# A change to a kernel

A Trainium2 kernel in raw Bass. Each change is traced through the code before it is run; then its result is given, and at the end why.

## The inputs

From the reference program:

~~~python
D_MODEL = 1024
BATCH = 1
SEQ = 1024
DEPTH = 1
DEC_BATCH = 8
DEC_SEQ = 1
PAST_LEN = 2048
PAGE_SIZE = 128
FFN_DIM = 2816
RWKV_HEADS = 8
RWKV_HEAD = 64
RWKV_DIM = RWKV_HEADS * RWKV_HEAD
DECAY_LORA = 64
ICLR_LORA = 64
GATE_LORA = 128
RWKV_PROJ = 3 * RWKV_DIM + DECAY_LORA + ICLR_LORA + GATE_LORA
LNX_EPS = 64e-5
MLA_HEADS = 8
QK_NOPE = 64
QK_ROPE = 32
V_HEAD = 64
Q_LORA = 768
KV_LORA = 256
CACHE_W = KV_LORA + QK_ROPE
MLA_SCALE = (QK_NOPE + QK_ROPE) ** -0.5
ROPE_BASE = 10000.0
Q_BLOCK = 128
MEM_TOKENS = 256
MEM_HEADS = 4
MEM_HEAD_DIM = 128
MEM_DIM = MEM_HEADS * MEM_HEAD_DIM
N_BRANCH = 3
IN_PROJ = RWKV_PROJ + Q_LORA + KV_LORA + QK_ROPE + MEM_DIM + N_BRANCH * D_MODEL
IN_SPLITS = (RWKV_PROJ,
             RWKV_PROJ + Q_LORA,
             RWKV_PROJ + Q_LORA + KV_LORA,
             RWKV_PROJ + Q_LORA + KV_LORA + QK_ROPE,
             RWKV_PROJ + Q_LORA + KV_LORA + QK_ROPE + MEM_DIM)
RMS_EPS = 1e-6
PAGE_POOL_SPARE = 4
~~~

The reference program's inputs, by name, type and shape:

~~~text
x_prompt: float32 [1, 1024, 1024]
x_sample: float32 [8, 1, 1024]
cache_mla: float32 [1, 160, 128, 288]
state_rwkv: float32 [1, 8, 8, 64, 64]
state_shift: float32 [1, 8, 1792]
cache_mem_k: float32 [1, 8, 256, 4, 128]
cache_mem_v: float32 [1, 8, 256, 4, 128]
page_table: int32 [8, 16]
mem_prompt: float32 [1, 256, 1024]
ffn1_pre: float32 [1, 1024]
ffn1_post: float32 [1, 1024]
ffn1_gate: float32 [1, 1024, 2816]
ffn1_up: float32 [1, 1024, 2816]
ffn1_down: float32 [1, 2816, 1024]
mix_pre: float32 [1, 1024]
mix_post: float32 [1, 1024]
w_in: float32 [1, 1024, 6432]
rwkv_mu: float32 [1, 1792]
rwkv_w0: float32 [1, 512]
rwkv_w2: float32 [1, 64, 512]
rwkv_a0: float32 [1, 512]
rwkv_a2: float32 [1, 64, 512]
rwkv_g2: float32 [1, 128, 512]
rwkv_k_k: float32 [1, 512]
rwkv_k_a: float32 [1, 512]
rwkv_r_k: float32 [1, 8, 64]
rwkv_lnx_g: float32 [1, 512]
rwkv_lnx_b: float32 [1, 512]
rwkv_w_o: float32 [1, 512, 1024]
mla_q_norm: float32 [1, 768]
mla_w_qb: float32 [1, 768, 768]
mla_kv_norm: float32 [1, 256]
mla_w_uk: float32 [1, 256, 8, 64]
mla_w_uv: float32 [1, 256, 8, 64]
mla_w_o: float32 [1, 512, 1024]
mem_norm: float32 [1, 1024]
mem_w_k: float32 [1, 1024, 512]
mem_w_v: float32 [1, 1024, 512]
mem_w_o: float32 [1, 512, 1024]
w_out: float32 [1, 1024, 1024]
ffn2_pre: float32 [1, 1024]
ffn2_post: float32 [1, 1024]
ffn2_gate: float32 [1, 1024, 2816]
ffn2_up: float32 [1, 1024, 2816]
ffn2_down: float32 [1, 2816, 1024]
~~~

## The kernel

This version passes the check below. Parts that the changes do not touch are left out, as marked.

~~~python
import numpy as np
import concourse.bass as bass
from concourse import mybir
from contextlib import ExitStack
F32 = mybir.dt.float32
ALU = mybir.AluOpType
ACT = mybir.ActivationFunctionType
AX = mybir.AxisListType
P = 128
D = 1024
DT = D // P
SEQ = 1024
DEC = 8
T = SEQ + DEC
NT = 3
TG = T // NT
FFN = 2816
FT = FFN // P
RMS_EPS = 1e-6
class Count:
    def __init__(self, k, name):
        self.sem = k.nc.alloc_semaphore(name=name)
        k.semaphores.append(self.sem)
        self.n = 0
    def up(self, instruction, by=1):
        instruction.then_inc(self.sem, by)
        self.n += by
        return self.n
# ... lines 29 to 32 left out
        before, k.semaphores = k.semaphores, []
# ... lines 34 to 54 left out
def load_x(k):
# ... lines 56 to 61 left out
    bank = [k.ps[s][:, :].rearrange("p (f t) -> p f t", f=4) for s in range(4)]
# ... lines 63 to 113 left out
def store_y(k, src):
# ... lines 115 to 120 left out
    bank = [k.ps[s][:, :].rearrange("p (f t) -> p f t", f=4) for s in range(4)]
# ... lines 122 to 182 left out
    def __init__(self, k, name, src, n, cols, half=1.0):
        self.k, self.src, self.n, self.cols, self.half = k, src, n, cols, half
# ... lines 185 to 190 left out
        self.act_s = Steps(k, name + "_squares", [("sq", f) for f in range(n)] + ["root"])
        self.dve_s = Steps(k, name + "_pairs", [("pair", i) for i in range(n // 2)] + ["sum", "inverse"])
        self.pe_s = Steps(k, name + "_sums", list(range(n // 2)) + ["spread"])
        self.chain = Count(k, name + "_inverse_chain")
    def columns(self, op):
        ins = op(self.k.rms_col[:, 0:self.full], self.sums[:, 0:self.full, :])
# ... lines 197 to 217 left out
        ins = self.columns(lambda out, x: self.k.nc.vector.reciprocal(out, out))
# ... lines 219 to 238 left out
def rms_norm(k, name, src, n, gain, dst=None, residual=None, half=1.0, cols=T, to_src=False, fetch=None):
# ... lines 240 to 246 left out
    with nc.Block() as block:
# ... lines 248 to 257 left out
        def add(eng, f):
            return eng.tensor_tensor(to[:, f, :], out[:, f, :], residual[:, f, :], ALU.add)
# ... lines 260 to 281 left out
def project(k, name, x, kt, w_dram, col0, n, out):
# ... lines 283 to 287 left out
    src = w_dram.rearrange("(f p) n -> p f n", p=P)
    def load(sp, s, i):
        sp.dma_start(w[:, s], src[:, :, bass.ds(col0 + i * P, P)]).then_inc(landed[s].sem, 16)
    with nc.Block() as block:
# ... lines 292 to 313 left out
        def _(act):
            act.sem_inc(stored.sem, 2 * NT)
# ... lines 316 to 323 left out
class Steps:
    def __init__(self, k, name, steps, primed=False):
        self.sem = k.nc.alloc_semaphore(name=name)
        k.semaphores.append(self.sem)
        self.steps, self.per, self.primed, self.at = list(steps), len(steps), primed, 0
    def prime(self, eng):
        eng.sem_inc(self.sem, self.per)
    def done(self, ins, step):
        assert self.steps[self.at % self.per] == step, (self.steps[self.at % self.per], step)
        self.at += 1
        ins.then_inc(self.sem, 1)
    def wait(self, eng, step, it=0, before=0):
        n = self.steps.index(step) + 1 + self.per * (int(self.primed) - before)
        eng.wait_ge(self.sem, it * self.per + n)
RH, RN = 8, 64
RD = RH * RN
RT = RD // P
RPROJ = 3 * RD + 64 + 64 + 128
RPT = RPROJ // P
CH = 64
# ... lines 344 to 355 left out
def rwkv_vectors(k):
# ... lines 357 to 364 left out
    pe_s = Steps(k, "vec_products", [(m, j) for j in J for m in "za"] + [("sum", j) for j in J])
    act_s = Steps(k, "vec_functions", ["tanh", "gate"] + [(m, j) for j in J for m in "sa"] +
                  [("root", j) for j in J] + [(m, j) for j in J for m in ("up", "down", "prev")])
    dve_s = Steps(k, "vec_elementwise", [(m, j) for j in J for m in ("sq",)] +
                  [("kn", j) for j in J] + [(m, j) for j in J for m in ("cum", "scaled")])
    chain = Count(k, "vec_chain")
# ... lines 371 to 375 left out
    with nc.Block() as block:
# ... lines 377 to 382 left out
        def _(pe):
# ... lines 384 to 398 left out
            act_s.wait(pe, ("a", RT - 1))
            for j in J:
                dve_s.wait(pe, ("sq", j))
# ... lines 402 to 433 left out
        def _(dve):
            def link(ins):
                chain.up(ins)
                dve.wait_ge(chain.sem, chain.n)
# ... lines 438 to 440 left out
                dve_s.done(nc.vector.tensor_tensor(k.A[:, 4 + j], kn[:, j], kn[:, j], ALU.mult), ("sq", j))
# ... lines 442 to 451 left out
            dve_s.wait(dve, ("kn", RT - 1))
            for j in J:
# ... lines 454 to 460 left out
                link(nc.vector.tensor_copy(k.chunk_decay[:, :, j],
                                           up.rearrange("p (c t) -> p c t", t=CH)[:, :, CH - 1]))
                act_s.wait(dve, ("down", j))
                link(nc.vector.tensor_tensor(kk_[:, j, 0:SEQ], kk_[:, j, 0:SEQ], down, ALU.mult))
                link(nc.vector.tensor_tensor(a_[:, j, 0:SEQ], a_[:, j, 0:SEQ], down, ALU.mult))
                act_s.wait(dve, ("prev", j))
                dve_s.done(nc.vector.scalar_tensor_tensor(out=kn[:, j, 0:SEQ], in0=kn[:, j, 0:SEQ], scalar=-1.0,
                                                          in1=prev, op0=ALU.mult, op1=ALU.mult), ("scaled", j))
# ... lines 469 to 592 stand in the diff
                    if s == 1:
                        dve_s.wait(pe, ("state", 0), it)
# ... lines 595 to 683 stand in the diff
    names = "rwkvab"
    srcs = [k.C[:, 8:12], k.C[:, 0:4], k.C[:, 12:16], k.C[:, 16:20], k.A[:, 0:4], k.C[:, 4:8]]
    W = k.W[:, :, :].rearrange("p s c -> p (s c)")
    S = W[:, 0:2048].rearrange("p (i j) -> p i j", j=RN)
    tmp = W[:, 2048:4096].rearrange("p (i j) -> p i j", j=RN)
    rows = k.rwflat[0:DEC, 0:6 * RD].rearrange("p (m c) -> p m c", m=6)
# ... lines 690 to 695 left out
    turned = Count(k, "vectors_turned")
# ... lines 697 to 700 left out
    chain = Count(k, "step_chain")
# ... lines 702 to 709 left out
    state = k.io["state_rwkv"][0].rearrange("b h (x i) j -> (b h x) i j", x=2)
    state_out = k.io["wkv_sample"][0].rearrange("b h (x i) j -> (b h x) i j", x=2)
    with nc.Block() as block:
        @block.sync
        def _(sp):
            sp.dma_start(S, state).then_inc(state_landed.sem, 16)
            sp.wait_ge(copied.sem, 6)
            sp.dma_start(rows2, rows).then_inc(put.sem, 16)
# ... lines 718 to 727 left out
            sp.dma_start(state_out, S).then_inc(stored.sem, 16)
# ... lines 729 to 734 left out
        def _(pe):
            for m in range(6):
# ... lines 737 to 740 left out
                ins.then_inc(turned.sem, 1)
# ... lines 742 to 753 left out
        def _(act):
            nc.scalar.activation(srcs[1][:, :, SEQ:T], srcs[1][:, :, SEQ:T], ACT.Exp, scale=-DECAY)\
                .then_inc(decayed.sem, 1)
            for m in range(6):
                act.wait_ge(turned.sem, m + 1)
                nc.scalar.activation(rows[:, m], k.ps[m][0:DEC, :], ACT.Copy).then_inc(copied.sem, 1)
# ... lines 760 to 766 left out
        def _(dve):
            def link(ins):
                chain.up(ins)
                dve.wait_ge(chain.sem, chain.n)
# ... lines 771 to 782 left out
            nc.vector.tensor_tensor(S, S, tmp, ALU.add).then_inc(stepped.sem, 1)
            dve.wait_ge(stepped.sem, 1)
            link(nc.vector.tensor_tensor(tmp, S, over_rows(0), ALU.mult))
            nc.vector.tensor_reduce(o, tmp, AX.X, ALU.add).then_inc(stepped.sem, 1)
@stage
def rwkv_finish(k):
# ... lines 789 to 792 left out
    pe_s = Steps(k, "fin_sums", [(m, j) for j in J for m in ("mean", "bonus", "var", "g")])
    act_s = Steps(k, "fin_functions", [(m, j) for j in J for m in ("root", "g")])
    dve_s = Steps(k, "fin_elementwise", [(m, j) for j in J for m in ("rk", "centred", "done")])
    chain = Count(k, "fin_chain")
# ... lines 797 to 800 left out
    with nc.Block() as block:
# ... lines 802 to 842 left out
        def _(dve):
            def link(ins):
                chain.up(ins)
                dve.wait_ge(chain.sem, chain.n)
            for j in J:
# ... lines 848 to 850 left out
                for g in G:
                    nc.vector.scalar_tensor_tensor(out=o[:, j, grp(g)], in0=k.ps[g][:, 0:TG], scalar=-1.0 / RN,
                                                   in1=o[:, j, grp(g)], op0=ALU.mult, op1=ALU.add)\
                        .then_inc(chain.sem, 1)
                chain.n += NT
                dve.wait_ge(chain.sem, chain.n)
                dve_s.done(nc.vector.tensor_tensor(square, o[:, j], o[:, j], ALU.mult), ("centred", j))
                pe_s.wait(dve, ("bonus", j))
                for g in G:
                    nc.vector.tensor_tensor(out[:, j, grp(g)], k.ps[3 + g][:, 0:TG], v[:, j, grp(g)], ALU.mult)\
                        .then_inc(chain.sem, 1)
                chain.n += NT
                act_s.wait(dve, ("root", j))
                dve.wait_ge(chain.sem, chain.n)
# ... lines 865 to 870 left out
                dve_s.done(nc.vector.tensor_tensor(out[:, j], out[:, j], k.gbuf[:, :], ALU.mult), ("done", j))
# ... lines 872 to 913 left out
def ffn_core(k, name, w_gate, w_up, w_down):
# ... lines 915 to 917 left out
    U = ("gu0", "gu1", "down")
# ... lines 919 to 925 left out
    pe_s = Steps(k, name + "_products", gu_steps + dn_steps, primed=True)
# ... lines 927 to 929 left out
    act_s = Steps(k, name + "_functions", steps_of(("sig", "hi")), primed=True)
    dve_s = Steps(k, name + "_sums", steps_of(("silu", "h", "lo")) + dn_steps, primed=True)
    first = Count(k, name + "_first_weights_high")
# ... lines 933 to 937 left out
    def load(sp, u, i):
# ... lines 939 to 1076 left out
class SplitWeights:
    def __init__(self, k, name, src, n):
        self.k, self.src, self.n = k, src, n
# ... lines 1080 to 1084 left out
    def load(self, sp, s, i):
# ... lines 1086 to 1111 left out
        ins = k.nc.tensor.matmul(out, parts[:, a, cols], k.XR[:, b, f, grp(g)],
                                 start=first and n == 0, stop=last and n == 2)
# ... lines 1114 to 1117 left out
    src = w_dram.rearrange("(f p) n -> p f n", p=P)
# ... lines 1119 to 1171 left out
def rwkv_project(k):
    nc = k.nc
    n = RPT
    src = k.io["w_in"][0].rearrange("(f p) n -> p f n", p=P)
# ... lines 1176 to 1182 left out
    chain = Count(k, "rwkv_mix_chain")
# ... lines 1184 to 1187 left out
    rows = k.C[0:DEC + 1, 16:18, :].rearrange("p a t -> p (a t)")[:, 0:RPROJ]
    rows_out = k.A[0:DEC + 1, 0:2, :].rearrange("p a t -> p (a t)")[:, 0:RPROJ]
    before = k.sq[:, 1, 0:RPT * DEC].rearrange("p (j b) -> p j b", b=DEC)
# ... lines 1191 to 1193 left out
    with nc.Block() as block:
# ... lines 1195 to 1229 left out
        def _(act):
# ... lines 1231 to 1246 left out
            for q in range(4):
                act.wait_ge(rows_ready.sem, q + 1)
                wide = min(4 * P, RPROJ - 4 * q * P)
# ... lines 1250 to 1300 left out
NOPE, ROPE, VH = 64, 32, 64
# ... lines 1302 to 1309 left out
MTOK = MEM // P
# ... lines 1311 to 1327 left out
    pe_s = Steps(k, "pe_products", ["key", "swap"] + [("rows", i) for i in range(NQ + 1)])
    act_s = Steps(k, "pe_copies", ["w", "key"] + [("rows", i) for i in range(NQ + 1)])
    dve_s = Steps(k, "pe_rotated", ["w", "cos", "sin", "key"])
# ... lines 1331 to 1404 left out
def prompt_attention(k, name, mla):
# ... lines 1406 to 1413 left out
    wide = VH if mla else P
# ... lines 1415 to 1426 left out
    blocks = [n // P for n in keys]
# ... lines 1428 to 1434 left out
    pe_s = Steps(k, name + "_products", [(s, x) for s in S2 for x in head_steps + (["swap"] if mla else []) + order],
                 primed=True)
    act_s = Steps(k, name + "_functions",
                  [(s, x) for s in S2 for x in head_steps + [y for y in order for y in
                   ([("exp", y[1])] if y[0] == "S" else [("T", y[1])] if y[0] == "T" else [("O", y[1])])]],
                  primed=True)
    dve_s = Steps(k, name + "_softmax",
                  [(s, x) for s in S2 for x in ["q"] + [(m, i) for i in range(nq) for m in ("max", "prob")]],
                  primed=True)
    pool_s = Steps(k, name + "_operands", [(x, s) for s in S2 for x in ("high", "low", "kv")]) if not mla else None
    chain = Count(k, name + "_chain")
    links = [0]
    per_chain = 2 * ((1 if mla else 0) + 2 * nq)
    with nc.Block() as block:
# ... lines 1449 to 1485 left out
        def _(pe):
            def settled():
                pe.sem_inc(k.settled.sem, 1)
            pe_s.prime(pe)
            with pe.Fori(0, heads // 2) as it:
                for s in S2:
# ... lines 1492 to 1528 left out
                    for m, i in order:
                        if m == "S":
# ... lines 1531 to 1536 left out
                            for b in range((keys[i] + 511) // 512):
                                n = min(512, keys[i] - 512 * b)
                                last = mla and b == (keys[i] - 1) // 512
# ... lines 1540 to 1553 left out
                        else:
# ... lines 1555 to 1557 left out
                            lo = VH * s if mla else 0
# ... lines 1559 to 1565 left out
        def _(act):
            act_s.prime(act)
            with act.Fori(0, heads // 2) as it:
                for s in S2:
# ... lines 1570 to 1581 left out
                    for m, i in order:
# ... lines 1583 to 1591 left out
                        else:
                            pe_s.wait(act, (s, ("O", i)), it)
                            lo = VH * s if mla else 0
                            at = bass.ds(it, 1) if mla else bass.ds(it * 2 + s, 1)
# ... lines 1596 to 1636 left out
def decode_attention(k):
# ... lines 1638 to 1645 left out
    turned = [k.ps[0:3], k.ps[3:6]]
# ... lines 1647 to 1653 left out
    rs = misc[:, 432:440]
# ... lines 1655 to 1675 left out
    pe_s = Steps(k, "dec_products", order, primed=True)
    act_s = Steps(k, "dec_copies", act_order, primed=True)
    dve_s = Steps(k, "dec_softmax", dve_order, primed=True)
    chain = Count(k, "dec_chain")
# ... lines 1680 to 1689 left out
    def pages(eng, it, s, part):
# ... lines 1691 to 1693 left out
        with eng.Fori(0, NPAGE // 4) as pair:
            at = []
# ... lines 1696 to 1702 left out
    with nc.Block() as block:
# ... lines 1704 to 1719 left out
        def _(pe):
            def settled():
                pe.sem_inc(k.settled.sem, 1)
# ... lines 1723 to 1800 left out
            for h in range(MH_):
                lo = (h % 2) * VH
# ... lines 1803 to 1814 left out
        def _(act):
            for j in range(4):
                set_pe.wait(act, ("wukT", j))
                dst = k.W[0:NOPE, 0, 512 * j:512 * (j + 1)]
# ... lines 1819 to 1889 left out
def memory_keys(k, gain):
# ... lines 1891 to 1895 left out
    rows = [k.C[:, 10, 0:MTOK * 512].rearrange("p (t c) -> p t c", t=MTOK), k.memV]
# ... lines 1897 to 1899 left out
    pe_s = Steps(k, "mem_turned", range(4))
    act_s = Steps(k, "mem_copied", range(4))
# ... lines 1902 to 1930 left out
    pe_s = Steps(k, "mem_multiplied", [(m, t) for m in range(2) for t in range(MTOK)] + ["kT0", "kT1"])
    act_s = Steps(k, "mem_rows", [(m, t) for m in range(2) for t in range(MTOK)] + ["kT0", "kT1"])
# ... lines 1933 to 1967 left out
def decode_memory(k):
# ... lines 1969 to 1977 left out
    rs = k.W[:, 1, 132:164]
    pe_s = Steps(k, "dm_products", ["q", "mT", "mB", "sum"] + [("o", b) for b in B8])
    act_s = Steps(k, "dm_copies", ["q", "exp"])
    dve_s = Steps(k, "dm_softmax", [("s", b) for b in B8] + ["mx", "diag", "sub", "rs", "out"])
# ... lines 1982 to 1984 left out
    chain = Count(k, "dm_chain")
    def rows(src, b):
        return src[0, b].rearrange("(t p) h c -> p t (h c)", p=P)
    with nc.Block() as block:
        @block.sync
        def _(sp):
# ... lines 1991 to 1998 left out
            for b in range(2, DEC):
                dve_s.wait(sp, ("s", b - 2))
                sp.dma_start(keys[b % 2], rows(k.io["cache_mem_k"], b)).then_inc(klanded[b % 2].sem, 16)
            for b in range(2, DEC):
                pe_s.wait(sp, ("o", b - 2))
                sp.dma_start(vals[b % 2], rows(k.io["cache_mem_v"], b)).then_inc(vlanded[b % 2].sem, 16)
# ... lines 2005 to 2030 left out
        def _(dve):
            def link(ins):
                chain.up(ins)
                dve.wait_ge(chain.sem, chain.n)
# ... lines 2035 to 2057 left out
            dve_s.wait(dve, "rs")
# ... lines 2059 to 2063 left out
def merge(k):
# ... lines 2065 to 2075 left out
    pe_s = Steps(k, "merge_products", steps, primed=True)
    act_s = Steps(k, "merge_functions", work, primed=True)
    dve_s = Steps(k, "merge_sums", [x for m in work for x in ([m] if m[0] == "w" or m[0] == 0 else [("mult",) + m, m])],
                  primed=True)
    first = Count(k, "merge_first_weights_high")
# ... lines 2081 to 2092 left out
    with nc.Block() as block:
        @block.sync
        def _(sp):
# ... lines 2096 to 2100 left out
            def refill(j, last):
                for b in B3:
                    if b:
                        dve_s.wait(sp, ("w", b), j)
                        sp.sem_inc(k.settled.sem, 1)
                        load_gate(sp, b, j + 1)
                    pe_s.wait(sp, (b, NT - 1), j)
                    sp.sem_inc(k.settled.sem, 1)
                    load_out(sp, b, j + 1)
                if not last:
                    dve_s.wait(sp, ("w", 0), j)
                    sp.sem_inc(k.settled.sem, 1)
# ... lines 2113 to 2117 left out
        def _(pe):
            pe_s.prime(pe)
            pe.wait_ge(first_split.sem, 1)
            with pe.Fori(0, DT) as j:
                for b in B3:
                    dve_s.wait(pe, ("w", b), j, before=1 if b == 0 else 0)
                    pe.wait_ge(out_landed[b].sem, j * 16 + 16)
                    for g in G:
                        if b:
                            dve_s.wait(pe, (b - 1, g) if b == 1 else ("mult", b - 1, g), j)
                        else:
                            dve_s.wait(pe, ("mult", NB - 1, g), j, before=1)
# ... lines 2130 to 2137 left out
        def _(act):
            act.wait_ge(gate_landed[0].sem, 16)
            nc.scalar.activation(parts[0][:, 0, :], raw[0], ACT.Copy).then_inc(first.sem, 1)
            act_s.prime(act)
            def once(j, last):
                for m in work:
                    if m[0] == "w":
                        b = m[1]
                        if b:
                            act.wait_ge(gate_landed[b].sem, j * 16 + 16)
                            pe_s.wait(act, (b, NT - 1), j, before=1)
# ... lines 2149 to 2159 left out
                    else:
                        dve_s.wait(act, (NB - 1, g), j, before=1)
# ... lines 2162 to 2164 left out
        def _(dve):
            dve.wait_ge(first.sem, 1)
# ... lines 2167 to 2169 left out
            def once(j, last):
                for m in work:
# ... lines 2172 to 2185 left out
                    dve_s.done(nc.vector.tensor_tensor(t, t, x, ALU.mult), ("mult",) + m)
                    dve_s.wait(dve, ("mult",) + m, j)
                    dve_s.wait(dve, (b - 1, g), j)
                    dve_s.done(nc.vector.tensor_tensor(out, out, t, ALU.add), m)
            whole(dve, once)
def shape_constants():
    c = np.arange(P)
    s, t = c[:, None] % CH, np.arange(CH)[None, :]
    resets = np.broadcast_to((np.arange(SEQ) % CH != 0), (P, SEQ))
# ... lines 2195 to 2200 stand in the diff
    ang = (freqs[:, None] * pos[None, :]).astype(np.float64)
    i = np.arange(ROPE)
    perm = i[:, None] == (i[None, :] + half) % ROPE
    cos = np.concatenate([np.cos(ang), np.cos(ang)])
# ... lines 2205 to 2211 stand in the diff
           ("rwkv_r_k", RT), ("rwkv_lnx_g", RT), ("rwkv_lnx_b", RT), ("mla_q_norm", 6), ("mla_kv_norm", 2),
           ("mem_norm", DT)]
def build(nc, dram, outs):
    k = Kit()
    k.nc = nc
    k.semaphores = []
    k.io = {**dram, **outs}
    with ExitStack() as ctx:
        k.ctx = ctx
        def sb(name, shape):
            return ctx.enter_context(nc.sbuf_tensor(name, shape, F32))
        base = (nc.sbuf_base + 31) // 32 * 32
        sb("area", [P, (3 * DT + 4) * T + 18 * D + 8])
        def at(name, shape, first, dtype=F32):
            return nc.alloc_sbuf_tensor_at(name, shape, dtype, offset=base + 4 * first)
        k.A, k.B, k.C = at("A", [P, DT, T], 0), at("B", [P, DT, T], DT * T), at("C", [P, FT, T], 2 * DT * T)
        k.W = at("W", [P, 2, FT * P], (2 * DT + FT) * T)
        k.XR = at("XR", [P, 2, DT, T], DT * T, R32)
        k.hidR = at("hidR", [P, 2, 2, T], 3 * DT * T, R32)
        k.wR = at("wR", [P, 3, 2, 2 * D], (3 * DT + 4) * T, R32)
# ... lines 2232 to 2237 stand in the diff
        k.t6 = k.sq[:, :, :].rearrange("p a t -> p (a t)").rearrange("p (g t) -> p g t", g=2 * NT)
        k.ident, k.ones, k.headones = sb("ident", [P, P]), sb("ones", [P, P]), sb("headones", [P, P])
# ... lines 2240 to 2246 stand in the diff
        k.rw = k.rwflat[:, 0:2 * 1792].rearrange("p (s c) -> p s c", s=2)
        k.rowbuf = k.W[:, 1, 1024:1024 + T + 1]
        k.gbuf = k.W[:, 1, 0:T]
        k.gram_mask = k.gram[:, :].unsqueeze(1).to_broadcast([P, RT, 2 * CH])
# ... lines 2251 to 2257 stand in the diff
        k.ps = [psum[:, i, :] for i in range(8)]
        k.psw = [psum[:, 2 * i:2 * i + 2, :].rearrange("p b c -> p (b c)") for i in range(4)]
        k.h_spill = nc.dram_tensor("h_spill", [P, DT, T], F32).ap()
        k.t_scratch = nc.dram_tensor("t_scratch", [6, DEC, RD], F32).ap()
        k.o_scratch = nc.dram_tensor("o_scratch", [DEC, RD], F32).ap()
        k.perm, k.causal = sb("perm", [P, ROPE]), sb("causal", [P, P])
# ... lines 2264 to 2267 left out
        k.settled = Count(k, "products_may_start")
        k.u_low = nc.dram_tensor("u_low", [P, DT, T], F32).ap()
        k.memT = k.C[:, 12, 0:MH * MEM].rearrange("p (h t) -> p h t", h=MH)
        k.memV = k.C[:, 21, 0:MTOK * 512].rearrange("p (t c) -> p t c", t=MTOK)
        k.Bc = k.C[:, 2:22, :].rearrange("p a t -> p (a t)")[:, 0:4 * (NPAGE + 1) * CW]\
# ... lines 2273 to 2279 stand in the diff
            src = dram[name][0]
            if name == "rwkv_r_k":
                src = src.rearrange("h n -> (h n)")
            k.const_loads.append((v[name], src.rearrange("(f p) -> p f", p=P)))
            at += n
# ... lines 2285 to 2336 left out
~~~

## The check

Each version is built for the chip and then run in the instruction-level simulator with its race detector on. The run must end, and the outputs must be finite and agree with the reference within bounds. A version can fail by a data race, a semaphore race, a deadlock, NaN or inf, wrong values, a read of memory that it has not written, or a refusal by the build. The simulator fills memory that was never written with NaN and refuses most reads of bytes that still belong to an earlier tile.

## Change 1, to the kernel above

~~~diff
--- before.py
+++ after.py
@@ -469,124 +469,137 @@
 @stage
 def rwkv_scan(k):
     nc = k.nc
-    nhead = [(h, q) for h in range(RT) for q in range(2)]
-    R2 = range(2)
+    R2, H = range(2), range(RT)
     LV = [2, 4, 8, 16, 32]
-    W0, W1 = k.W[:, 0], k.W[:, 1]
-    base = [W0, W1]
-    def view(s, at, c):
-        return base[s][:, at:at + RT * c].rearrange("p (h c) -> p h c", h=RT)
-    AR = [view(s, 0, 128) for s in R2]
-    Bt = [view(s, 512, 64) for s in R2]
-    Kt = [view(s, 768, 64) for s in R2]
-    Vt = [view(s, 1024, 64) for s in R2]
-    G1 = [view(s, 1280, 128) for s in R2]
-    G2 = [view(s, 1792, 128) for s in R2]
-    X = k.rw
-    def wide(s, i, c=64):
-        return X[:, s, i * 256:i * 256 + RT * c].rearrange("p (h c) -> p h c", h=RT)
-    Vm = [view(s, 2304, 64) for s in R2]
-    Bm = [view(s, 2560, 64) for s in R2]
-    Km = [wide(s, 0) for s in R2]
-    NT_ = [wide(s, 1) for s in R2]
-    Tm = [wide(s, 2) for s in R2]
-    TT = [wide(s, 3) for s in R2]
-    Ym = [wide(s, 4) for s in R2]
-    Wm = [wide(s, 5) for s in R2]
-    Um = [wide(s, 6) for s in R2]
+    U5 = RT * P
+    sq_flat = k.sq[:, :, :].rearrange("p a t -> p (a t)")
+    units = [k.scan_w[:, i * U5:(i + 1) * U5] for i in range(15)] + \
+            [k.rwflat[:, i * U5:(i + 1) * U5] for i in range(8)] + \
+            [sq_flat[:, i * U5:(i + 1) * U5] for i in range(4)] + [k.rs[:, i * U5:(i + 1) * U5] for i in range(2)]
+    PER = 14
+    def wide(s, i):
+        return units[PER * s + i].rearrange("p (h c) -> p h c", h=RT)
+    def narrow(s, i, part):
+        return units[PER * s + i][:, part * 256:(part + 1) * 256].rearrange("p (h c) -> p h c", h=RT)
+    Bd = Yd = [wide(s, 0) for s in R2]
+    Kd = Nd = [wide(s, 1) for s in R2]
+    Ad = [wide(s, 2) for s in R2]
+    Vd = Ud = [wide(s, 3) for s in R2]
+    Td = [wide(s, 4) for s in R2]
+    Gd = [wide(s, 5) for s in R2]
+    Bmd = [wide(s, 6) for s in R2]
+    Kmd = [wide(s, 7) for s in R2]
+    Vmd = [wide(s, 8) for s in R2]
+    Sd = units[2 * PER].rearrange("p (h c) -> p h c", h=RT)
+    AR = [wide(s, 9) for s in R2]
+    Bt = Um = [narrow(s, 10, 0) for s in R2]
+    Vm = [narrow(s, 10, 1) for s in R2]
+    G1 = [wide(s, 11) for s in R2]
+    G2 = [narrow(s, 12, 0) for s in R2]
+    Tm = [narrow(s, 12, 1) for s in R2]
+    TT = [narrow(s, 13, 0) for s in R2]
+    Ym = Wm = [narrow(s, 13, 1) for s in R2]
     ST = k.ST
     bank = [[k.ps[4 * s + b][:, :] for b in range(4)] for s in R2]
+    stacked_ident = k.masks[:, 2, :]
     def half(b, lo, c):
         return b[:, lo:lo + RT * c].rearrange("p (h c) -> p h c", h=RT)
+    def blocks(op, out, *ins):
+        for q in R2:
+            rows = slice(64 * q, 64 * q + 64)
+            last = op(out[rows, :, 64 * q:64 * q + 64], *[x[rows] for x in ins])
+        return last
+    def copy(out, x):
+        return nc.scalar.activation(out, x, ACT.Copy)
+    turned_after = {2: 0, 4: 1}
     pe_s = Steps(k, "scan_products",
                  [(m, s) for s in R2 for m in ("gram", "turned")] +
                  [(m, s, l) for l in LV for m in ("Y", "Z") for s in R2] +
-                 [(m, s) for s in R2 for m in ("W", "U", "OS")], primed=True)
+                 [(m, s) for s in R2 for m in ("W", "U", "S", "O")], primed=True)
     act_s = Steps(k, "scan_copies",
-                  [("turned", s) for s in R2] + [("Y", s, l) for l in LV for s in R2] +
-                  [(m, s) for s in R2 for m in ("W", "U", "O")], primed=True)
+                  [("load", s) for s in R2] +
+                  [x for l in LV for x in [("Y", s, l) for s in R2] +
+                   ([("turned", turned_after[l])] if l in turned_after else [])] +
+                  [(m, s) for s in R2 for m in ("W", "U", "Ud", "O")], primed=True)
     dve_s = Steps(k, "scan_masks_and_sums",
-                  [("gram", s) for s in R2] + [("first", s) for s in R2] +
-                  [("T", s, l) for l in LV for s in R2] + [("state", s) for s in R2], primed=True)
+                  [("load", s) for s in R2] + [("gram", s) for s in R2] + [("first", s) for s in R2] +
+                  [(m, s, l) for l in LV for s in R2 for m in ("T", "Td")] +
+                  [(m, s) for s in R2 for m in ("state", "Sd")], primed=True)
     pool_s = Steps(k, "scan_operands", [("load", s) for s in R2] + [("level", s, l) for l in LV for s in R2])
-    load_c = Count(k, "scan_loads")
     zeroed = Count(k, "scan_zeroed")
     chain = Count(k, "scan_state_chain")
-    settled_at = Count(k, "scan_products_may_start")
     with nc.Block() as block:
         @block.gpsimd
         def _(pool):
             nc.gpsimd.memset(ST[:, :, :], 0.0).then_inc(zeroed.sem, 1)
+            nc.gpsimd.memset(k.scan_w[:, 0:9 * U5], 0.0).then_inc(zeroed.sem, 1)
+            pool.wait_ge(zeroed.sem, 5)
             with pool.Fori(0, NCH // 2) as it:
                 for s in R2:
-                    pe_s.wait(pool, ("OS", s), it, before=1)
+                    pe_s.wait(pool, ("O", s), it, before=1)
+                    at = bass.ds((it * 2 + s) * CH, CH)
+                    nc.gpsimd.tensor_copy(AR[s][:, :, 0:64], k.A[:, 0:4, at])
+                    nc.gpsimd.tensor_copy(AR[s][:, :, 64:128], k.C[:, 8:12, at])
+                    nc.gpsimd.tensor_copy(Bt[s], k.C[:, 4:8, at])
                     dve_s.wait(pool, ("state", s), it, before=1)
-                    at = bass.ds((it * 2 + s) * CH, CH)
-                    for src, dst in ((k.A[:, 0:4, at], AR[s][:, :, 0:64]), (k.C[:, 8:12, at], AR[s][:, :, 64:128]),
-                                     (k.C[:, 4:8, at], Bt[s]), (k.C[:, 12:16, at], Kt[s]),
-                                     (k.C[:, 16:20, at], Vt[s])):
-                        nc.gpsimd.tensor_copy(dst, src).then_inc(load_c.sem, 1)
-                    pool.wait_ge(load_c.sem, it * 10 + 5 * s + 5)
                     pool_s.done(nc.gpsimd.tensor_copy(k.decay_now[:, s:s + 1, :],
                                                       k.chunk_decay[:, bass.ds(it * 2 + s, 1), :]), ("load", s))
                 for l in LV:
                     for s in R2:
-                        dve_s.wait(pool, ("gram", s), it)
-                        if l > 2:
+                        if l == 2:
+                            dve_s.wait(pool, ("gram", s), it)
+                            pe_s.wait(pool, ("turned", s), it)
+                        else:
                             pe_s.wait(pool, ("Y", s, l // 2), it)
-                        pool_s.done(nc.gpsimd.tensor_tensor(NT_[s], G1[s][:, :, 0:64], k.level_mask[l], ALU.mult),
-                                    ("level", s, l))
+                        pool_s.done(nc.gpsimd.tensor_tensor(
+                            Nd[s].rearrange("p h (q c) -> p h q c", q=2),
+                            G1[s][:, :, 0:64].unsqueeze(2).to_broadcast([P, RT, 2, CH]), k.level_blocks[l], ALU.mult),
+                            ("level", s, l))
         @block.tensor
         def _(pe):
             pe_s.prime(pe)
-            pe.wait_ge(zeroed.sem, 1)
-            def settled():
-                pe.sem_inc(settled_at.sem, 1)
-            def mm(out, lhsT, rhs, start=True, stop=True, q=0):
-                return nc.tensor.matmul(out, lhsT, rhs, start=start, stop=stop)
-            def lane(t, h, q, lo=0, c=64):
-                return t[64 * q:64 * q + 64, h, lo:lo + c]
+            pe.wait_ge(zeroed.sem, 5)
+            mm = nc.tensor.matmul
             with pe.Fori(0, NCH // 2) as it:
                 for s in R2:
                     b = bank[s]
                     pool_s.wait(pe, ("load", s), it)
+                    act_s.wait(pe, ("load", s), it)
+                    dve_s.wait(pe, ("load", s), it)
                     act_s.wait(pe, ("O", s), it, before=1)
                     dve_s.wait(pe, ("state", s), it, before=1)
-                    settled()
-                    for h, q in nhead:
-                        mm(lane(half(b[0], 0, 128), h, q, 0, 128), lane(Bt[s], h, q), lane(AR[s], h, q, 0, 128))
-                    for h, q in nhead:
-                        mm(lane(half(b[1], 0, 128), h, q, 0, 128), lane(Kt[s], h, q), lane(AR[s], h, q, 0, 128))
-                    for h, q in nhead:
-                        ins = mm(lane(half(b[2], 0, 64), h, q), lane(AR[s], h, q), lane(Bt[s], h, q))
+                    for h in H:
+                        mm(half(b[0], 0, 128)[:, h], Bd[s][:, h], AR[s][:, h], start=True, stop=True)
+                    for h in H:
+                        mm(half(b[1], 0, 128)[:, h], Kd[s][:, h], AR[s][:, h], start=True, stop=True)
+                    for h in H:
+                        ins = mm(half(b[2], 0, 64)[:, h], Ad[s][:, h], Bt[s][:, h], start=True, stop=True)
                     pe_s.done(ins, ("gram", s))
-                    for src, dst in ((Vt[s], half(b[3], 0, 64)), (Bt[s], half(b[3], 256, 64)), (Kt[s], half(b[2], 256, 64))):
-                        if src is Kt[s]:
+                    for src, dst in ((Vd[s], half(b[3], 0, 64)), (Bd[s], half(b[3], 256, 64)), (Kd[s], half(b[2], 256, 64))):
+                        if src is Kd[s]:
                             dve_s.wait(pe, ("gram", s), it)
-                            settled()
-                        for h, q in nhead:
-                            ins = mm(lane(dst, h, q), lane(src, h, q), k.ident[64 * q:64 * q + 64, 64 * q:64 * q + 64])
+                        for h in H:
+                            ins = mm(dst[:, h], src[:, h], stacked_ident, start=True, stop=True)
                     pe_s.done(ins, ("turned", s))
                 for l in LV:
                     for s in R2:
-                        b = bank[s]
                         pool_s.wait(pe, ("level", s, l), it)
                         if l == 2:
                             dve_s.wait(pe, ("first", s), it)
                         else:
                             dve_s.wait(pe, ("T", s, l // 2), it)
-                        settled()
-                        for h, q in nhead:
-                            ins = mm(lane(half(b[0], 0, 64), h, q), lane(NT_[s], h, q), lane(Tm[s], h, q))
+                        for h in H:
+                            ins = mm(half(bank[s][0], 0, 64)[:, h], Nd[s][:, h], Tm[s][:, h], start=True, stop=True)
                         pe_s.done(ins, ("Y", s, l))
                     for s in R2:
-                        b = bank[s]
                         act_s.wait(pe, ("Y", s, l), it)
-                        settled()
-                        for h, q in nhead:
-                            mm(lane(half(b[1], 0, 64), h, q), lane(TT[s], h, q), lane(Ym[s], h, q))
-                        for h, q in nhead:
-                            ins = mm(lane(half(b[1], 256, 64), h, q), lane(Ym[s], h, q), lane(TT[s], h, q))
+                        if l > 2:
+                            dve_s.wait(pe, ("Td", s, l // 2), it)
+                        if l < LV[-1]:
+                            for h in H:
+                                mm(half(bank[s][1], 0, 64)[:, h], Td[s][:, h], Ym[s][:, h], start=True, stop=True)
+                        for h in H:
+                            ins = mm(half(bank[s][1], 256, 64)[:, h], Yd[s][:, h], TT[s][:, h], start=True, stop=True)
                         pe_s.done(ins, ("Z", s, l))
                 for s in R2:
                     b = bank[s]
@@ -595,89 +608,122 @@
                     else:
                         dve_s.wait(pe, ("state", 1), it, before=1)
                     act_s.wait(pe, ("turned", s), it)
-                    dve_s.wait(pe, ("T", s, LV[-1]), it)
-                    settled()
-                    for h, q in nhead:
-                        mm(lane(half(b[0], 0, 64), h, q), lane(AR[s], h, q), lane(ST, h, q), stop=False)
-                        ins = mm(lane(half(b[0], 0, 64), h, q), lane(G2[s], h, q), lane(Vm[s], h, q), start=False)
+                    for h in H:
+                        mm(half(b[0], 0, 64)[:, h], Ad[s][:, h], ST[:, h], start=True, stop=False)
+                        ins = mm(half(b[0], 0, 64)[:, h], Gd[s][:, h], Vm[s][:, h], start=False, stop=True)
                     pe_s.done(ins, ("W", s))
                     act_s.wait(pe, ("W", s), it)
-                    settled()
-                    for h, q in nhead:
-                        ins = mm(lane(half(b[1], 0, 64), h, q), lane(TT[s], h, q), lane(Wm[s], h, q))
+                    dve_s.wait(pe, ("Td", s, LV[-1]), it)
+                    for h in H:
+                        ins = mm(half(b[1], 0, 64)[:, h], Td[s][:, h], Wm[s][:, h], start=True, stop=True)
                     pe_s.done(ins, ("U", s))
                     act_s.wait(pe, ("U", s), it)
-                    settled()
-                    for h, q in nhead:
-                        mm(lane(half(b[3], 0, 64), h, q), lane(Bm[s], h, q), lane(Um[s], h, q), stop=False)
-                        mm(lane(half(b[3], 0, 64), h, q), lane(Km[s], h, q), lane(Vm[s], h, q), start=False)
-                    for h, q in nhead:
-                        o = lane(half(b[2], 0, 64), h, q)
-                        mm(o, lane(ST, h, q), lane(AR[s], h, q, 64), stop=False)
-                        mm(o, lane(Um[s], h, q), lane(G1[s], h, q, 64), start=False, stop=False)
-                        ins = mm(o, lane(Vm[s], h, q), lane(G2[s], h, q, 64), start=False)
-                    pe_s.done(ins, ("OS", s))
+                    for h in H:
+                        mm(half(b[3], 0, 64)[:, h], Kmd[s][:, h], Vm[s][:, h], start=True, stop=False)
+                        ins = mm(half(b[3], 0, 64)[:, h], Bmd[s][:, h], Um[s][:, h], start=False, stop=True)
+                    pe_s.done(ins, ("S", s))
+                    act_s.wait(pe, ("Ud", s), it)
+                    if s == 1:
+                        dve_s.wait(pe, ("Sd", 0), it)
+                    else:
+                        dve_s.wait(pe, ("Sd", 1), it, before=1)
+                    for h in H:
+                        o = half(b[2], 0, 64)[:, h]
+                        mm(o, Sd[:, h], AR[s][:, h, 64:128], start=True, stop=False)
+                        mm(o, Ud[s][:, h], G1[s][:, h, 64:128], start=False, stop=False)
+                        ins = mm(o, Vmd[s][:, h], G2[s][:, h], start=False, stop=True)
+                    pe_s.done(ins, ("O", s))
         @block.scalar
         def _(act):
             act_s.prime(act)
+            act.wait_ge(zeroed.sem, 5)
             with act.Fori(0, NCH // 2) as it:
                 for s in R2:
-                    b = bank[s]
-                    pe_s.wait(act, ("turned", s), it)
-                    nc.scalar.activation(Vm[s], half(b[3], 0, 64), ACT.Copy)
-                    nc.scalar.activation(Bm[s], half(b[3], 256, 64), ACT.Copy)
-                    act_s.done(nc.scalar.activation(Km[s], half(b[2], 256, 64), ACT.Copy), ("turned", s))
+                    pe_s.wait(act, ("O", s), it, before=1)
+                    at = bass.ds((it * 2 + s) * CH, CH)
+                    blocks(copy, Vd[s], k.C[:, 16:20, at])
+                    act_s.done(blocks(copy, Kd[s], k.C[:, 12:16, at]), ("load", s))
                 for l in LV:
                     for s in R2:
                         pe_s.wait(act, ("Y", s, l), it)
-                        act_s.done(nc.scalar.activation(Ym[s], half(bank[s][0], 0, 64), ACT.Copy), ("Y", s, l))
+                        if l > 2:
+                            pe_s.wait(act, ("Z", s, l // 2), it)
+                        y = half(bank[s][0], 0, 64)
+                        copy(Ym[s], y)
+                        act_s.done(blocks(copy, Yd[s], y), ("Y", s, l))
+                    if l in turned_after:
+                        s = turned_after[l]
+                        b = bank[s]
+                        copy(Vm[s], half(b[3], 0, 64))
+                        blocks(copy, Vmd[s], half(b[3], 0, 64))
+                        blocks(copy, Bmd[s], half(b[3], 256, 64))
+                        act_s.done(blocks(copy, Kmd[s], half(b[2], 256, 64)), ("turned", s))
                 for s in R2:
                     b = bank[s]
                     pe_s.wait(act, ("W", s), it)
-                    act_s.done(nc.scalar.activation(Wm[s], half(b[0], 0, 64), ACT.Copy), ("W", s))
+                    act_s.done(copy(Wm[s], half(b[0], 0, 64)), ("W", s))
                     pe_s.wait(act, ("U", s), it)
-                    act_s.done(nc.scalar.activation(Um[s], half(b[1], 0, 64), ACT.Copy), ("U", s))
-                    pe_s.wait(act, ("OS", s), it)
-                    act_s.done(nc.scalar.activation(k.C[:, 0:4, bass.ds((it * 2 + s) * CH, CH)],
-                                                    half(b[2], 0, 64), ACT.Copy), ("O", s))
+                    act_s.done(copy(Um[s], half(b[1], 0, 64)), ("U", s))
+                    act_s.done(blocks(copy, Ud[s], half(b[1], 0, 64)), ("Ud", s))
+                    pe_s.wait(act, ("O", s), it)
+                    act_s.done(copy(k.C[:, 0:4, bass.ds((it * 2 + s) * CH, CH)], half(b[2], 0, 64)), ("O", s))
         @block.vector
         def _(dve):
             dve_s.prime(dve)
+            nc.vector.memset(k.scan_w[:, 14 * U5:15 * U5], 0.0).then_inc(zeroed.sem, 1)
+            nc.vector.memset(k.rwflat[:, 0:8 * U5], 0.0).then_inc(zeroed.sem, 1)
+            nc.vector.memset(units[2 * PER], 0.0).then_inc(zeroed.sem, 1)
+            dve.wait_ge(zeroed.sem, 5)
+            def add(out, x):
+                return nc.vector.tensor_tensor(out, out, x, ALU.add)
             with dve.Fori(0, NCH // 2) as it:
+                for s in R2:
+                    pe_s.wait(dve, ("O", s), it, before=1)
+                    at = bass.ds((it * 2 + s) * CH, CH)
+                    blocks(nc.vector.tensor_copy, Bd[s], k.C[:, 4:8, at])
+                    dve_s.done(blocks(nc.vector.tensor_copy, Ad[s], k.A[:, 0:4, at]), ("load", s))
                 for s in R2:
                     b = bank[s]
                     pe_s.wait(dve, ("gram", s), it)
                     pool_s.wait(dve, ("load", s), it)
                     nc.vector.tensor_tensor(G1[s], half(b[0], 0, 128), k.gram_mask, ALU.mult)
-                    nc.vector.tensor_tensor(G2[s], half(b[1], 0, 128), k.gram_mask, ALU.mult)
+                    blocks(lambda o, x, m: nc.vector.tensor_tensor(o, x, m, ALU.mult),
+                           Gd[s], half(b[1], 0, 128)[:, :, 0:64], k.gram_mask[:, :, 0:64])
+                    nc.vector.tensor_tensor(G2[s], half(b[1], 0, 128)[:, :, 64:128], k.gram_mask[:, :, 64:128], ALU.mult)
                     dve_s.done(nc.vector.tensor_tensor(Tm[s], half(b[2], 0, 64), k.first_mask, ALU.mult),
                                ("gram", s))
                 for s in R2:
                     dve_s.wait(dve, ("gram", s), it)
                     nc.vector.tensor_tensor(TT[s], G1[s][:, :, 0:64], k.first_mask_t, ALU.mult).then_inc(chain.sem, 1)
-                    dve.wait_ge(chain.sem, it * 6 + 2 * s + 1)
-                    nc.vector.tensor_tensor(Tm[s], Tm[s], k.ident4, ALU.add).then_inc(chain.sem, 1)
-                    dve.wait_ge(chain.sem, it * 6 + 2 * s + 2)
-                    dve_s.done(nc.vector.tensor_tensor(TT[s], TT[s], k.ident4, ALU.add), ("first", s))
+                    dve.wait_ge(chain.sem, it * 8 + 3 * s + 1)
+                    add(Tm[s], k.ident4).then_inc(chain.sem, 1)
+                    dve.wait_ge(chain.sem, it * 8 + 3 * s + 2)
+                    add(TT[s], k.ident4).then_inc(chain.sem, 1)
+                    dve.wait_ge(chain.sem, it * 8 + 3 * s + 3)
+                    dve_s.done(blocks(nc.vector.tensor_copy, Td[s], TT[s]), ("first", s))
                 for l in LV:
                     for s in R2:
                         pe_s.wait(dve, ("Z", s, l), it)
-                        if l == 2:
-                            dve_s.wait(dve, ("first", s), it)
+                        dve_s.wait(dve, ("first", s) if l == 2 else ("Td", s, l // 2), it)
+                        z, zt = half(bank[s][1], 0, 64), half(bank[s][1], 256, 64)
+                        if l < LV[-1]:
+                            dve_s.done(add(Tm[s], z), ("T", s, l))
+                            add(TT[s], zt)
+                            dve_s.done(blocks(lambda o, x: add(o, x), Td[s], zt), ("Td", s, l))
                         else:
-                            dve_s.wait(dve, ("T", s, l // 2), it)
-                        nc.vector.tensor_tensor(Tm[s], Tm[s], half(bank[s][1], 0, 64), ALU.add)
-                        dve_s.done(nc.vector.tensor_tensor(TT[s], TT[s], half(bank[s][1], 256, 64), ALU.add),
-                                   ("T", s, l))
+                            for q in R2:
+                                rows = slice(64 * q, 64 * q + 64)
+                                dve_s.done(add(Td[s][rows, :, 64 * q:64 * q + 64], zt[rows]), (("T", "Td")[q], s, l))
                 for s in R2:
-                    pe_s.wait(dve, ("OS", s), it)
-                    nc.vector.tensor_tensor(ST[:, :, :], ST[:, :, :], half(bank[s][3], 0, 64), ALU.add)\
-                        .then_inc(chain.sem, 1)
-                    dve.wait_ge(chain.sem, it * 6 + s + 5)
+                    pe_s.wait(dve, ("S", s), it)
+                    add(ST[:, :, :], half(bank[s][3], 0, 64)).then_inc(chain.sem, 1)
+                    dve.wait_ge(chain.sem, it * 8 + s + 7)
                     dve_s.done(nc.vector.tensor_tensor(ST[:, :, :], ST[:, :, :],
                                                        k.decay_now[:, s, :].unsqueeze(2).to_broadcast([P, RT, RN]),
                                                        ALU.mult), ("state", s))
                     dve_s.wait(dve, ("state", s), it)
+                    pe_s.wait(dve, ("O", s), it)
+                    dve_s.done(blocks(nc.vector.tensor_copy, Sd, ST[:, :, :]), ("Sd", s))
 @stage
 def rwkv_sample_step(k):
     nc = k.nc
@@ -2195,6 +2241,8 @@
     strict, upto = s < t, s <= t
     masks = [(t % 2 == 0) & (s == t + 1), (s % 2 == 0) & (t == s + 1), s == t]
     masks += [(s // (2 * l) == t // (2 * l)) & (s % (2 * l) < l) & (t % (2 * l) >= l) for l in (2, 4, 8, 16, 32)]
+    own = (c[:, None, None] // CH) == np.arange(2)[None, :, None]
+    level_blocks = np.stack([m[:, None, :] & own for m in masks[3:]], 1)
     half = ROPE // 2
     freqs = np.float32(10000.0) ** (-np.arange(half, dtype=np.float32) / np.float32(half))
     pos = np.concatenate([np.arange(SEQ), np.full(DEC, PAST)]).astype(np.float32)
@@ -2205,7 +2253,7 @@
     sin = np.concatenate([-np.sin(ang), np.sin(ang)])
     causal = np.where(c[None, :] <= c[:, None], 0.0, NEG)
     out = {"c_cos": cos, "c_sin": sin, "c_perm": perm, "c_causal": causal, "c_ident": np.eye(P), "c_headones": (c[:, None] // RN) == (c[None, :] // RN), "c_resets": resets,
-           "c_gram": np.concatenate([strict, upto], 1), "c_masks": np.stack(masks, 1)}
+           "c_gram": np.concatenate([strict, upto], 1), "c_masks": np.stack(masks[:3], 1), "c_levels": level_blocks}
     return {name: np.ascontiguousarray(a, dtype=np.float32) for name, a in out.items()}
 VECTORS = [("ffn1_pre", DT), ("ffn1_post", DT), ("mix_pre", DT), ("mix_post", DT), ("ffn2_pre", DT),
            ("ffn2_post", DT), ("rwkv_mu", RPT), ("rwkv_w0", RT), ("rwkv_a0", RT), ("rwkv_k_k", RT), ("rwkv_k_a", RT),
@@ -2232,6 +2280,7 @@
         k.praw, k.pR = at("praw", [P, 2, D], (2 * DT + FT) * T), at("pR", [P, 2, 2, D], (2 * DT + FT) * T + 2 * D, R32)
         k.gateR = at("gateR", [P, 3, 2, D], (2 * DT + FT) * T, R32)
         k.w_o = at("w_o", [P, 3, 4 * P], (2 * DT + FT) * T + 6 * D)
+        k.scan_w = at("scan_w", [P, 15 * RT * P], (2 * DT + FT) * T)
         k.wraw = at("wraw", [P, 3, 2 * D], (3 * DT + 4) * T + 12 * D)
         k.rs, k.sq = sb("rs", [P, T]), sb("sq", [P, 2, T])
         k.t3 = k.sq[:, :, :].rearrange("p a t -> p (a t)")[:, 0:NT * TG].rearrange("p (g t) -> p g t", g=NT)
@@ -2240,7 +2289,7 @@
         k.eps_col, k.lnx_eps, k.mu_now = sb("eps", [P, 1]), sb("lnx_eps", [P, 1]), sb("mu_now", [P, 1])
         k.vec = sb("vec", [P, sum(n for _, n in VECTORS)])
         k.gram = sb("gram", [P, 2 * CH])
-        k.masks = sb("masks", [P, 8, CH])
+        k.masks, k.levels = sb("masks", [P, 3, CH]), sb("levels", [P, 5, 2, CH])
         k.ST, k.st_rows = sb("ST", [P, RT, RN]), sb("st_rows", [P, RT, RN])
         k.chunk_decay, k.decay_now = sb("chunk_decay", [P, NCH, RT]), sb("decay_now", [P, 2, RT])
         k.rwflat = k.A[:, 4:8, :].rearrange("p a t -> p (a t)")
@@ -2251,7 +2300,8 @@
         def over_pairs(i):
             return k.masks[:, i, :].unsqueeze(1).to_broadcast([P, RT, CH])
         k.first_mask, k.first_mask_t, k.ident4 = over_pairs(0), over_pairs(1), over_pairs(2)
-        k.level_mask = {l: over_pairs(3 + i) for i, l in enumerate((2, 4, 8, 16, 32))}
+        k.level_blocks = {l: k.levels[:, i].unsqueeze(1).to_broadcast([P, RT, 2, CH])
+                          for i, l in enumerate((2, 4, 8, 16, 32))}
         psum = ctx.enter_context(nc.psum_tensor("banks", [P, 8, 512], F32))
         k.psum_flat = psum[:, :, :].rearrange("p b c -> p (b c)")
         k.rms_col = sb("rms_col", [P, T // P + 1])[:, :]
@@ -2273,7 +2323,7 @@
             .rearrange("p (s g c) -> p s g c", s=4, g=NPAGE + 1)
         k.const_loads = [(k.causal[:, :], k.io["c_causal"]), (k.pages[:, :], k.io["page_table"].rearrange("b g -> (b g)").unsqueeze(0)),
                          (k.ident[:, :], k.io["c_ident"]), (k.headones[:, :], k.io["c_headones"]), (k.gram[:, :], k.io["c_gram"]),
-                         (k.masks[:, :, :], k.io["c_masks"])]
+                         (k.masks[:, :, :], k.io["c_masks"]), (k.levels[:, :, :, :], k.io["c_levels"])]
         at, v = 0, {}
         for name, n in VECTORS:
             v[name] = k.vec[:, at:at + n]
~~~

### Trace

1. Hunks in order.
 - `rwkv_scan` head: per-head 64-row operands become 128x128 block-diagonal tiles in 512-float `units` (15 in `k.scan_w`, 8 in `k.rwflat`, 4 in `sq_flat`, 2 in `k.rs`). Step lists of `pe_s`, `act_s`, `dve_s` change; `load_c` and `settled_at` go.
 - Pool: two memsets, wait for `zeroed` 5, fewer copies, and `Nd` built from `k.level_blocks`.
 - PE: full 128-row matmuls; "OS" splits into "S" and "O".
 - ACT: loads `Vd`, `Kd`; copies Y; delayed "turned".
 - DVE: three memsets; loads `Bd`, `Ad`; masks, `Td`, `Sd`.
 - Constants: `c_masks` holds 3, `c_levels` is new; `k.scan_w`, `k.levels`, `k.level_blocks` are new.

2. Space. `scan_w` is an alias at (2·8+22)·1032 = 39216 floats, length 7680, ending at 46896. The area is 28·1032+18·1024+8 = 47336, so it fits. `masks` shrinks from 512 to 192 floats and `levels` adds 640: +320 floats, 1280 bytes. A total cannot be formed from the printed lines. `rwflat` is 4·1032 = 4128 ≥ 4096. `sq_flat` is 2064 ≥ 2048. `rs` is 1032 ≥ 1024. Count: 15+8+4+2 = 29 = 2·14+1, so `Sd` is units[28], in `rs`.

3. Which units need zeros? s=0 block-diagonals are units 0–8, in `scan_w`. s=1 are units 14–22: unit 14 is in `scan_w`, and 15–22 are the eight `rwflat` units. Pool clears 0–8; DVE clears 14, `rwflat[0:4096]` and units[28]. All 19 block-diagonal tiles are cleared. Increments on `zeroed`: Pool 2, DVE 3, total 5. Pool, PE, ACT and DVE each wait for 5. Dense tiles 9–13 and 23–27 need no zeros if fully written.

4. Does a live buffer overlap? `rwflat` is `k.A[:,4:8]`; the scan reads `k.A[:,0:4]`. In `rwkv_vectors`, `k.A[:,4+j]` holds squares, a scratch use. `scan_w` is the old `k.W` region: `k.W` covers 2·2816 = 5632 floats, but `scan_w` runs to 7680. Beyond it lie `pR`, `gateR`, `w_o` and `wraw` aliases, weights of other stages. `wraw` starts at (3·8+4)·1032+12·1024 = 41184, and those are loaded inside their own stages. `k.C` ends at 39216, exactly where `scan_w` starts. `k.sq` and `k.rs` are scratch of norms; whether anything in them survives to a later stage is not printed. `k.rowbuf`/`gbuf` lie in `k.W`, which the old scan also overwrote up to 2816 in each half, columns 0:2816 with `view` at 2560+256. So all 5632 were already overwritten.

5. Aliases inside one s. `Bd=Yd` (unit 0): `Bd` is read by gram and turned; `Yd` is first written by ACT after Y at l=2. PE runs in order and the wait on ("Y",s,2) follows "turned" on the same queue. `Bd` is rewritten by DVE after ("O",s) of the previous trip; the last `Yd` read, Z at l=32, is before O. `Kd=Nd` (unit 1): Pool waits for ("turned",s) before level 2. Next `Kd` writing on ACT waits for O. `Vd=Ud` (unit 3): `Ud` is written after U. `Bt=Um` narrow 10 part 0: `Bt` is read by gram; `Um` is written after U; Pool rewrites after O, and O uses `Ud`, while S uses `Um`, before O. `Ym=Wm`: `Wm` is written after W; are Z reads of `Ym` done? The last `Ym` read as rhs is the l=16 Z, and W follows. At l=32 `Ym` is still written by `copy(Ym[s], y)`, unread; ACT then writes `Wm` in the same bytes. This is ACT after ACT with waits on PE's W, and PE's Z at l=32 waited on act ("Y",s,32), signalled by the later in-order instruction. The order is closed.

6. Are earlier unsignalled instructions covered by the last one's increment? `blocks` signals only the second half; `copy(Vm…)` and G1 are unsignalled. This leans on in-order completion. The old code did the same with `Vm`, `Bm`, then `Km` signalled on ACT, and G1, G2, then `Tm` on DVE, and it passed; the skill calls those queues strict FIFO. For Pool, old code had load_c increments on all five copies and waited before `decay_now`. The new code signals only `decay_now`, after three unsignalled copies `AR`, `AR`, `Bt`. The Trainium skill says each Q7 core starts instruction N+1 when its share of N is done, and completion needs all eight; per core the order holds, so `decay_now` being done on all eight means each finished its earlier share. This also reads `chunk_decay`, on the same partitions. Old NT_ writes had single instructions. The simulator may or may not credit Pool order, as it does for ACT and DVE; the printed lines do not decide. The wait ("state", s) before `decay_now` stands between them, without effect on those three copies.

7. PSUM banks. Per s, banks 4s..4s+3. Gram: b0, b1, b2[0:256]; turned: b3 and b2[256:512], the last after the DVE "gram". Does Y(s,2) into b0 collide with DVE reading b0? It waits ("first",s), after gram. Z into b1: gram is done by then. ACT reads b3 and b2 for "turned" s=0 after the Y copies of l=2; no `pe_s.wait` for turned, but ACT waited on ("Y",s,2) for both s, later PE steps than turned for both. PE's next write to b3 is S and to b2 is O; W of s waits act ("turned",s). Closed.

8. Levels. Y(s,l) into b0 while ACT may read an earlier Y: PE's Z(s,l/2) waited on that Y copy, and PE is in order. Z(s,l) into b1 while DVE reads the previous Z: waits ("Td",s,l/2); at l=2, Y waited "first". `Td` is signalled after the unsignalled `add(TT)` and after T. PE's Y(s,l) needs only T, and reads `Tm`. But Z(s,l) writes b1 and Y writes b0, so DVE reading b1 during Y is fine. ACT overwrites `Ym`, `Yd` after waiting Z(s,l/2). `Nd` is rewritten by Pool after Y(s,l/2). Closed.

9. Does DVE overwrite `TT`/`Td` while Z reads? It waits ("Z",s,l). At l=32: T step then Td step, one per quadrant half: list order for s is T, Td, matching `(("T","Td")[q], s, l)`. `done` order otherwise: T(0,l),Td(0,l),T(1,l),Td(1,l) matches "for s for m". The l=32 adds read `Td`, last written at l=16, and the wait ("Td",s,16) covers it. At l=2, `add(Tm)`, `add(TT)` follow the "first" wait. W reads `Gd`, `Ad`, `Vm`; U reads `Td` after ("Td",s,32). Since Z only wrote half 256 at l=32, U writing b1[0:256] shares the bank with DVE's read, ordered by that wait.

10. W into b0 at the tail. Pending b0 reader: ACT's Y(s,32), waited by Z(s,32). `ST` for s=0: the hidden wait before `else` at s==1 gives ("state",0); s=0 uses ("state",1) before=1. First trip: primed, and `ST` zeroed by 5.

11. S and the state. DVE waits ("S",s), adds b3 into `ST`. Has PE finished reading `ST`? W precedes S. The chain: 8 per trip; first uses 3s+1..3s+3 (1..6), state it·8+s+7 gives 7, 8. Correct. `Sd` is rewritten after ("O",s), and O(s) waits for the previous `Sd`: s=1 on ("Sd",0), s=0 on ("Sd",1) of the previous trip. `Sd` for chunk s thus holds the state before it; initial zero. No cycle: state(s) needs only S(s), O(s) needs the earlier Sd.

12. Next-trip waits. PE gram waits `act` ("O",s) and ("state",s) before=1: b2, b3 and b0, b1 readers are done (the `Ud` reader of b1 precedes O on ACT). Pool overwrites `AR` after O; `G1`, `G2`, `Tm` by DVE after the current gram, which follows O. `decay_now` waits ("state",s). ACT's `k.C[:,0:4]` output copy for chunk s lies apart from loads of `C[:,4:20]`. Does the ACT step order hold? "load" s0,s1; Y 0,1 at l=2; turned 0; Y at l=4; turned 1; Y at l=8, 16 and 32; then W,U,Ud,O. It matches the list.

13. Deadlock trial over trips. In trip it, ACT loads need O of the previous trip for both s, and PE's O(1) needs `Sd` 0, then DVE ends with Sd 1 after O(1). DVE then loads. No engine waits forward. PE turned waits DVE gram(s), which waits gram(s) and Pool load; fine.

14. Algebra. Old Y used lhsT `NT_`, rhs `Tm`; now `Nd` block-diagonal gives the same. Old G2's first half is now `Gd`, the second half `G2`. Turned uses `stacked_ident` = masks[:,2], s==t with s = c mod 64: `Vd.T @ stacked` gives V.T per block. The W, U, S and O forms match. The s mod 64 in `masks` and `own` gives `level_blocks` shape [128,5,2,64], fitting `levels`. `to_broadcast([P,RT,2,CH])` on `k.levels[:, i].unsqueeze(1)` fits. Pool and DVE operands keep within four dimensions; Pool touches SBUF only. `add(Td[rows…], zt[rows])` and `blocks` read and write equal partitions. `ident4`'s use is unchanged.

15. PSUM accumulation: each h opens and closes a group before the next h, on disjoint columns. A later `start=True` in the same bank clears bits only; finished data stay. Formerly two row-tiled halves shared a bank; now a single tile does.

16. Weighing. The riskiest access is the early reuse of `Yd` and `Nd` over `Bd` and `Kd`, closed by `pe_s.wait(pool, ("turned", s), it)` and by the PE order ahead of ("Y", s, 2). What remains open is Pool's unsignalled `AR` and `Bt` copies ahead of `decay_now`, and unseen contents of `rs` and `sq`. No fault was followed to a failure, so a pass is the forecast.

Verdict before the run: it passes the check (chance of passing: 75 in 100).

### Result

The version failed with a data race.

~~~text
RaceCondition: Single-core race (core 0)
WRITE(ST) without proper synchronization with prior op READ(ST) which is DVE instruction #796, but this WRITE is only synchronized with DVE instructions through #795.
Prior Instruction I-3700 : DVE TensorCopy wait:S[scan_products]>=R[DVE_tmp_3697] out=[dt.float32@rs_set+512:[[1032, 64], [128, 4], [1, 64]]] in=[dt.float32@ST_set:[[256, 64], [1, 256]]] 
Current Instruction I-3705 : DVE TensorTensor wait:S[scan_products]>=R[DVE_tmp_3702] out=[dt.float32@ST_set:[[256, 128], [1, 256]]] in=[dt.float32@ST_set:[[256, 128], [1, 256]], dt.float32@banks_set+3584:[[4096, 128], [1, 256]]] op=AluOpType.add  update:S[scan_state_chain]++1
~~~

## Trying a fix

The prior read, DVE #796, writes `rs_set+512` on 64 partitions. That is `units[28]`, so it is the first half of the `blocks` copy of `ST` into `Sd`. The current write is `add(ST[:, :, :], ...)` for s=1, known to follow DVE only through #795, the `("state", 0)` multiply. It waits for PE's `("S", 1)`. PE has waited for `("state", 0)` before W of s=1, but waits for `("Sd", 0)` only after S, before O. No wait therefore puts the copy ahead of the add. The new `Sd` copy set this off. A repair is to make DVE wait for `("Sd", s)` before the next add. Directly after the copy, one line serves both chunks. The other printed same-engine rewrites have a wait that covers the earlier access.

~~~diff
--- before.py
+++ after.py
@@ -725,4 +725,5 @@
                     pe_s.wait(dve, ("O", s), it)
                     dve_s.done(blocks(nc.vector.tensor_copy, Sd, ST[:, :, :]), ("Sd", s))
+                    dve_s.wait(dve, ("Sd", s), it)
 @stage
 def rwkv_sample_step(k):
~~~

The increment of `("Sd", s)` sits on the second half of the copy and covers the first half too, as the `("gram", s)` increment covers its group. The wait names a step DVE has just issued, so it adds no cycle and changes no count or space. What could remain is a second fault behind this one: Pool's unsignalled `AR` and `Bt` copies. This was not followed to a failure, so a pass is likely. Chance of passing: 82 in 100.

The patched version passed the check.

The run confirms that waiting for `("Sd", s)` cures the fault for the check; the patched version was not run on a chip. The wait for s=0 closes the reported pair. For s=1 it adds more order than needed: next-trip waits already cover that copy, while the next loads now wait too. A wait before the `ST` add would serve as well. Pool's unsignalled copies and the space total raised no objection.

## Why change 1 failed

The rule comes from the message: a later write needs a synchronised order after an earlier read, even when both run on DVE; queue order is not enough for this checker. Before the change no DVE read of `ST` stood between the scaling multiply and the next `ST` add, and DVE waited for the multiply's `("state", s)` step at the end of each chunk.

A chip is probably not harmed. In the Trainium skill's VectorE model, an instruction whose SBUF input starts in another quadrant than the last one read is held until all earlier ones finish. The second half of the copy starts at partition 64 and the add at 0, so both are held.

On a chip. Only the checker objects to this; by the code and the pages no harm to the result on a chip follows (not run).

The trace in hindsight. Step 11 went wrong. It asked "Has PE finished reading `ST`? W precedes S" and checked PE as the only reader. The change adds a DVE reader as the last action of each s, directly ahead of the next s's `add(ST...)`. Listing the waits between those two lines within a trip gives `pe_s.wait(dve, ("S", s), it)` alone, which leads back to no wait for `("Sd", 0)`.

The line `dve_s.wait(dve, ("state", s), it)` looks like the old closing wait, but now stands before the new read.

Step 6 let the last instruction's increment cover earlier unsignalled ones of the same queue; the patched version keeps this, so it is not the fault. It does not order two accesses on one engine with no wait between them. Step 10 calls the `("state", 0)` wait before W of s=1 hidden; its lines are printed in the kernel, between the parts that stand in the diff. The Pool copies that step 16 left open stand unchanged in the patched version, which passed.

To carry over. When a change appends a new compute reader of a buffer to an engine's loop, find the next compute write of that buffer on the same engine and look for a wait or an explicit drain covering that reader, because between two such instructions this checker does not take queue order for write-after-read.
